# A change to a kernel

A Trainium2 kernel in raw Bass. Each change is traced through the code before it is run; then its result is given, and at the end why.

## The inputs

From the reference program:

~~~python
D_MODEL = 1024
BATCH = 1
SEQ = 256
DEPTH = 2
MEM_LEN = 256
POOL_WIDTH = D_MODEL // 2
POOL_GROUPS = 4
POOL_WINDOWS = (2, 4, 8, 16)
POOL_GROUP_IN = POOL_WIDTH // POOL_GROUPS
POOL_GROUP_OUT = D_MODEL // POOL_GROUPS
CONV_WIDTH = D_MODEL // 2
CONV_KERNEL = 31
IN_COLS = POOL_WIDTH + 2 * CONV_WIDTH + 2 * D_MODEL
N_XHEADS = 4
XHEAD_DIM = D_MODEL // N_XHEADS
D_FF = 2816
N_EXPERTS = 8
TOP_K = 2
N_DENSE = (DEPTH + 1) // 2
N_MOE = DEPTH // 2
EPS = 1e-6
kernel_name = "hybrid_pool_conformer_xattn_moe_trunk"
_drawn_inputs = setup_inputs
def setup_inputs(seed: int = 0) -> dict:
    key = jax.random.key(seed)
    ks = iter(jax.random.split(key, 32))
    f32 = jnp.float32
    def w(shape, fan_in):
        return jax.random.normal(next(ks), shape, f32) * (fan_in ** -0.5)
    def gain(shape):
        return 1.0 + 0.01 * jax.random.normal(next(ks), shape, f32)
    def bias(shape):
        return 0.01 * jax.random.normal(next(ks), shape, f32)
    return {
        "x": jax.random.normal(next(ks), (BATCH, SEQ, D_MODEL), f32),
        "mem": jax.random.normal(next(ks), (BATCH, MEM_LEN, D_MODEL), f32),
        "g_mix": gain((DEPTH, D_MODEL)),
        "w_in": w((DEPTH, D_MODEL, IN_COLS), D_MODEL),
        "w_pool": w((DEPTH, POOL_GROUPS, POOL_GROUP_IN, POOL_GROUP_OUT), POOL_GROUP_IN),
        "pool_scale": 1.0 + 0.02 * jax.random.normal(next(ks), (DEPTH, D_MODEL), f32),
        "w_dw": w((DEPTH, CONV_KERNEL, 1, CONV_WIDTH), CONV_KERNEL),
        "b_dw": bias((DEPTH, CONV_WIDTH)),
        "conv_ln_g": gain((DEPTH, CONV_WIDTH)),
        "conv_ln_b": bias((DEPTH, CONV_WIDTH)),
        "w_conv_out": w((DEPTH, CONV_WIDTH, D_MODEL), CONV_WIDTH),
        "w_mix_out": w((DEPTH, D_MODEL, D_MODEL), D_MODEL),
        "g_xattn": gain((DEPTH, D_MODEL)),
        "g_mem": gain((DEPTH, D_MODEL)),
        "w_xq": w((DEPTH, D_MODEL, D_MODEL), D_MODEL),
        "w_xkv": w((DEPTH, D_MODEL, 2 * D_MODEL), D_MODEL),
        "w_xo": w((DEPTH, D_MODEL, D_MODEL), D_MODEL),
        "g_ffn": gain((DEPTH, D_MODEL)),
        "w_ffn_gu": w((N_DENSE, D_MODEL, 2 * D_FF), D_MODEL),
        "w_ffn_down": w((N_DENSE, D_FF, D_MODEL), D_FF),
        "w_router": w((N_MOE, D_MODEL, N_EXPERTS), D_MODEL),
        "b_router": bias((N_MOE, N_EXPERTS)),
        "w_moe_gu": w((N_MOE, N_EXPERTS, D_MODEL, 2 * D_FF), D_MODEL),
        "w_moe_down": w((N_MOE, N_EXPERTS, D_FF, D_MODEL), D_FF),
        "g_final": gain((D_MODEL,)),
    }
def setup_inputs(seed=0):
    import zlib
    import numpy as np
    out = dict(_drawn_inputs(seed))
    spreads = {}
    factors = {'g_mix': 3.067,
     'conv_ln_g': 6.317,
     'conv_ln_b': 4.026,
     'g_xattn': 8.0,
     'g_mem': 8.0,
     'g_final': 185.002,
     'g_ffn': 8.0,
     'b_router': 64.0}
    for name, (base, spread) in spreads.items():
        noise = np.random.default_rng([zlib.crc32(name.encode()), seed]).standard_normal(out[name].shape)
        drawn = base * np.exp(spread * noise) if base else spread * noise
        out[name] = jnp.asarray(drawn.astype(out[name].dtype))
    for name, factor in factors.items():
        out[name] = (out[name] * factor).astype(out[name].dtype)
    return out
~~~

## The kernel

This version passes the check below. Parts that the changes do not touch are left out, as marked.

~~~python
from contextlib import ExitStack
import concourse.bass as bass
from concourse import mybir
F32 = mybir.dt.float32
F32R = mybir.dt.float32r
I32 = mybir.dt.int32
ALU = mybir.AluOpType
ACT = mybir.ActivationFunctionType
X_AXIS = mybir.AxisListType.X
P = 128
EPS = 1e-6
UNIT = 2048
# ... lines 13 to 18 left out
        self.of = {}
        self.before = {}
        self.last = [None] * 8
    def add(self, label, bank):
        self.used[bank] += 1
        assert label not in self.of, label
        self.of[label] = (bank, self.used[bank])
        self.before[label], self.last[bank] = self.last[bank], label
# ... lines 27 to 49 left out
def trunk(nc, x, mem, g_mix, w_in, w_pool, pool_scale, w_dw, b_dw, conv_ln_g, conv_ln_b, w_conv_out,
          w_mix_out, g_xattn, g_mem, w_xq, w_xkv, w_xo, g_ffn, w_ffn_gu, w_ffn_down, w_router,
          b_router, w_moe_gu, w_moe_down, g_final, out):
    DEPTH, D = g_mix.shape
    S = x.shape[1]
    KC = D // P
    NT = S // P
    CW = w_dw.shape[3]
    CC = CW // P
# ... lines 59 to 67 left out
    NE = w_moe_gu.shape[1]
# ... lines 69 to 78 left out
    def norm_id(kind, L):
        return {"mix": (0, 4), "mem": (1, 1), "xattn": (2, 5), "ffn": (3, 6), "final": (7, 7)}[kind][L]
    def plan_norm(kind, L, at=(4, 5, 6, 7), pieces=range(4)):
# ... lines 82 to 85 left out
    for (kind, L, j) in units:
        if kind in ("a", "b"):
# ... lines 88 to 100 left out
        elif kind in ("mix", "xo") and j % 2 == 0:
# ... lines 102 to 117 left out
        if (kind, j) in (("mix", 2), ("q", 0)):
# ... lines 119 to 121 left out
        if (kind, L, j) in (("xo", 1, 3), ("gu", 0, 0)):
# ... lines 123 to 131 left out
        if kind == "gu" and j % 2 == 1:
            plan.add(("hT", L, j // 2), 2)
            if j == 1:
                for t in range(NT):
                    for n in range(2):
                        plan.add(("ffn", L, n, t), 4 + 2 * n + t)
# ... lines 138 to 140 left out
    plan.add(("logits",), 5)
    plan.add(("rank",), 2)
    plan.add(("count",), 3)
    GATHER_BANK = (5, 6, 0, 1)
    for b in range(4):
# ... lines 146 to 153 stand in the diff
            per.add(("hT", b - 1), 2)
# ... lines 155 to 166 stand in the diff
        def sem(name):
            return ctx.enter_context(nc.semaphore(name))
        bank = [ctx.enter_context(nc.psum_tensor(f"bank{b}", [P, 512], F32)) for b in range(8)]
        bank_full = [sem(f"bank_full{b}") for b in range(8)]
        arena = sb("arena", [P, RING_M * UNIT])
# ... lines 172 to 204 left out
        xs = sb("xs", [P, NT, D])
        xn = sb("xn", [P, NT, D])
        XH = sb("XH", [P, KC, S], F32R)
        XL = sb("XL", [P, KC, S], F32R)
# ... lines 209 to 214 left out
        SH = sb("SH", [P, CC, S], F32R)
        SL = sb("SL", [P, CC, S], F32R)
        yh = SH[:, :, :].rearrange("p (n a) s -> p n (a s)", n=2)
        yl = SL[:, :, :].rearrange("p (n a) s -> p n (a s)", n=2)
# ... lines 219 to 222 left out
        PM = sh[:, 3, :].rearrange("p (t s) -> p t s", t=NT)
        hTh = sb("hTh", [P, 2, S], F32R)
        hTl = sb("hTl", [P, 2, S], F32R)
        PMr = hTh[:, 1, :].rearrange("p (t s) -> p t s", t=NT)
        PT = hTl[:, 1, :]
        ident = sb("ident", [P, P])
        upper = sb("upper", [P, P])
        ones = sb("ones", [P, P])
        iota = sb("iota", [P, P])
# ... lines 232 to 238 left out
        wr = sb("wr", [P, KC, NE])
        wrh = sb("wrh", [P, KC, NE], F32R)
        wrl = sb("wrl", [P, KC, NE], F32R)
        brow = sb("brow", [1, NE])
        bias = sb("bias", [P, NE])
        lgT = sb("lgT", [NE, S])
        rq = sb("rq", [P, NT])
        unused = sb("unused", [P, 4])
        lg = sb("lg", [P, 9, NT, NE])
        LOG, F1, L2, F2, SEL, COM, TMP, PRI, SC = (lg[:, i] for i in range(9))
        m12 = sb("m12", [P, 8, NT])
# ... lines 250 to 255 stand in the diff
        GC = {"mix": 0, "xattn": DEPTH * KC, "mem": 2 * DEPTH * KC, "ffn": 3 * DEPTH * KC}
        PS0 = 4 * DEPTH * KC
        BD0 = PS0 + DEPTH * KC
        LG0 = BD0 + DEPTH * CC
        LB0 = LG0 + DEPTH * CC
# ... lines 261 to 267 left out
        raw_landed = [sem(f"raw_landed{s}") for s in range(RING_M)]
        hi_ready, lo_ready, unit_used = sem("hi_ready"), sem("lo_ready"), sem("unit_used")
        x_in = [sem(f"x_in{t}") for t in range(NT)]
        mem_in_s, rows_in, router_in, grow_in, gfin_in = (sem(n) for n in (
            "mem_landed", "rows_in", "router_in", "grow_in", "gfin_in"))
        c_id0, c_id, c_one, c_iota, c_cnt0, c_cnt, c_pad, vec_ready = (sem(n) for n in (
            "const_zeroed", "const_ident", "const_ones", "const_iota", "count_iota", "count_ready",
            "pads_zero", "vec_ready"))
        c_half = sem("const_minus_half")
        sq_done, var_ready, rstd_ready, xn_ready, ht_hi, ht_lo = (sem(n) for n in (
            "sq_done", "var_ready", "rstd_ready", "xn_ready", "ht_hi", "ht_lo"))
        mT_hi, mT_lo, sig_b, cu_ready, gate_ready, pu_ready = (sem(n) for n in (
            "mT_hi", "mT_lo", "sig_b", "cu_ready", "gate_ready", "pu_ready"))
        pool_step, pooled_hi, pooled_lo, zp_ready, conv_step = (sem(n) for n in (
            "pool_step", "pooled_hi", "pooled_lo", "zpool_ready", "conv_step"))
        cen_ready, csq_ready, cvar, cstd, crstd, cnorm, csilu, s_hi, s_lo = (sem(n) for n in (
            "conv_centred", "conv_squared", "conv_var", "conv_std", "conv_rstd", "conv_normed", "conv_silu",
            "s_hi", "s_lo"))
        zc_ready, z_ready, z_hi, z_lo, x_add, kT_ready, v_ready, qT_ready = (sem(n) for n in (
            "zc_ready", "z_ready", "z_hi", "z_lo", "x_add", "kT_ready", "v_ready", "qT_ready"))
        mx_ready, nmx_ready, p_exp, rden, p_norm, pT_ready, o_hi, o_lo = (sem(n) for n in (
            "mx_ready", "nmx_ready", "p_exp", "rden", "p_norm", "pT_ready", "o_hi", "o_lo"))
        silu_done, h_ready, hT_hi, hT_lo = (sem(n) for n in ("silu_done", "h_ready", "hT_hi", "hT_lo"))
# ... lines 291 to 296 stand in the diff
        ROUTE_DIFF, ROUTE_RANK, ROUTE_COUNT = 10, 13, 16
        POOL_STEPS = 2 + 5 * CC
        def full(label):
            b, k = plan.of[label]
            return bank_full[b], k
        def mfull(label, it):
            b, k = per.of[label]
            return bank_full[b], it * per.used[b] + (base[b] + k)
        def bk(label):
            return bank[(plan.of.get(label) or per.of.get(label))[0]]
# ... lines 307 to 325 left out
        for (kind, j) in moe:
# ... lines 327 to 339 left out
        XN = {("mix", 0): 0, ("mem", 0): 1, ("mix", 1): 2, ("ffn", 1): 3}
        def xadd(L, stage, i):
            return 12 * L + {"mix": 0, "xo": 4, "ffn": 8}[stage] + i + 1
        def read(label):
# ... lines 344 to 358 left out
            return {
# ... lines 360 to 367 left out
                "cout": lambda b: (zc_ready, 4 * L + b + 1),
# ... lines 369 to 374 left out
                "hT": lambda b: (hT_lo, b + 1),
            }[kind](*r[1:])
        def mread(label, back, it):
            kind, *r = label
            s, n, k = {
                "gu": lambda b: (h_ready, NB, 2 * NB + b + 1),
# ... lines 381 to 387 stand in the diff
        def wsrc(kind, L, j):
            if kind in ("a", "b", "pin", "gate"):
                c0 = {"pin": 0, "a": CW, "b": 2 * CW, "gate": 3 * CW}[kind] + j * 256
                return w_in[L].rearrange("(k p) n -> p k n", p=P)[:, :, c0:c0 + 256]
# ... lines 392 to 398 left out
            if kind in ("mix", "xo", "v"):
                w = {"mix": w_mix_out, "xo": w_xo, "v": w_xkv}[kind]
                c0 = (D if kind == "v" else 0) + (j // 2) * 512
# ... lines 402 to 408 left out
        def wdst(kind, slot):
# ... lines 410 to 414 left out
            if kind == "gu":
                return r.rearrange("p (k s f) -> p k s f", k=4, s=2)
            if kind == "down":
                return r.rearrange("p (k n) -> p k n", k=2)
# ... lines 419 to 424 stand in the diff
        @block.sync
        def _(sp):
            for t in range(NT):
                sp.dma_start(xs[:, t, :], x[0].rearrange("(t p) d -> p t d", p=P)[:, t]).then_inc(x_in[t], 16)
# ... lines 429 to 434 left out
            sp.dma_start(rows[0:TAPS * CC, 1:1 + DEPTH, :],
# ... lines 436 to 461 left out
            for i in (0, 3, 1, 4, 5, 2, *range(6, RING_M)):
                if i < RING_A:
                    sp.wait_ge(lo_ready, last_dense[i] + 1)
                elif i == RING_A:
                    sp.wait_ge(s_lo, CC * DEPTH)
                    sp.wait_ge(o_lo, 4 * DEPTH)
# ... lines 468 to 471 left out
            sp.wait_ge(nit_ready, 1)
# ... lines 473 to 477 left out
            for i in range(2):
                sp.wait_ge(lo_ready, n * NM + (NA + i - RING_M + 1))
                sp.sem_inc(raw_landed[i], 32)
            for t in range(NT):
                sp.wait_ge(out_ready, t + 1)
                sp.dma_start(out[0].rearrange("(t p) d -> p t d", p=P)[:, t], xn[:, t]).then_inc(stored, 16)
# ... lines 484 to 487 left out
        for n, (kind, L, j) in enumerate(units):
# ... lines 489 to 492 left out
        for i, (kind, j) in enumerate(moe):
# ... lines 494 to 496 left out
        def _(pool):
            g = nc.gpsimd
            g.memset(ident[:, :], 0.0).then_inc(c_id0, 1)
# ... lines 500 to 502 left out
            g.affine_select(out=ident[:, :], in_=ident[:, :], compare_op=ALU.not_equal, fill=1.0, base=0,
                            pattern=[[-1, P]], channel_multiplier=1).then_inc(c_id, 1)
            g.affine_select(out=upper[:, :], in_=upper[:, :], compare_op=ALU.is_gt, fill=0.0, base=0,
                            pattern=[[1, P]], channel_multiplier=-1).then_inc(c_id, 1)
            g.iota(iota[:, :], pattern=[[1, P]], base=1, channel_multiplier=0,
                   allow_small_or_imprecise_dtypes=True).then_inc(c_iota, 1)
            g.iota(m16[:, :, :], pattern=[[0, CC], [1, PPAD]], base=1, channel_multiplier=0,
                   allow_small_or_imprecise_dtypes=True).then_inc(c_cnt0, 1)
            g.memset(cu[:, :, 0:PAD], 0.0).then_inc(c_pad, 1)
            g.memset(pu[:, :, 0:PPAD], 0.0).then_inc(c_pad, 1)
# ... lines 513 to 518 stand in the diff
                pool.wait_ge(var_ready, N + 1)
                g.tensor_tensor(rs[:, N, :], vv[:, N, :], mhalf[:, :], ALU.pow).then_inc(rstd_ready, 1)
            rstd(norm_id("mix", 0))
            rstd(norm_id("mem", 0))
            for L in range(DEPTH):
# ... lines 524 to 539 left out
                for c in range(CC):
                    w, w0 = views[c + 1]
                    g.tensor_tensor(m16[:, c, :], w[:, c - w0, PPAD:2 * PPAD], icnt[:, c, :],
                                    ALU.mult).then_inc(pool_step, 1)
                    g.tensor_scalar(w[:, c - w0, 2 * PPAD:], w[:, c - w0, 2 * PPAD:], 1.0 / WINDOWS[c], None,
                                    ALU.mult).then_inc(pool_step, 1)
                pool.wait_ge(pool_step, o + 2 + 3 * CC)
                for c in range(CC):
                    w, w0 = views[c + 1]
                    g.tensor_tensor(w[:, c - w0, PPAD:2 * PPAD], m16[:, c, :], pu[:, c, PPAD:2 * PPAD],
                                    ALU.subtract).then_inc(pool_step, 1)
                    g.tensor_tensor(w[:, c - w0, 2 * PPAD:], w[:, c - w0, 2 * PPAD:], pu[:, c, 2 * PPAD:],
                                    ALU.subtract).then_inc(pool_step, 1)
                rstd(norm_id("xattn", L))
# ... lines 554 to 559 stand in the diff
            a = nc.scalar
            def hi(n):
                if n >= NA:
                    i = n - NA
                    act.wait_ge(raw_landed[i % RING_M], landed_base[i % RING_M] + moe_landed[i])
# ... lines 565 to 569 left out
                a.activation(WH[:, n % HL, 0:width(n)], s[:, 0:width(n)], ACT.Copy).then_inc(hi_ready, 1)
            def squares(N, src, pieces, ready):
                for i, (m, t) in enumerate(pieces):
                    act.wait_ge(*ready(i, t))
                    ms = slice(m * 512, m * 512 + 512)
                    a.activation(xn[:, t, ms], src[:, t, ms], ACT.Square, scale=D ** -0.5,
                                 accum_out=ss[:, N, t, m:m + 1]).then_inc(sq_done, 1)
            BY_HALF = [(m, t) for m in range(2) for t in range(NT)]
            BY_TILE = [(m, t) for t in range(NT) for m in range(2)]
            def norm_hi(kind, L, pieces=range(4)):
                N = norm_id(kind, L)
# ... lines 581 to 590 left out
            def v_copies(L, m):
                for t in range(NT):
                    act.wait_ge(*full(("v", L, m, t)))
                    a.activation(v_sb[:, t, m * 512:m * 512 + 512], bk(("v", L, m, t))[:, :],
                                 ACT.Copy).then_inc(v_ready, 1)
            def copy_hi(out, in_, full_label, s):
                act.wait_ge(*full(full_label))
                a.activation(out, in_, ACT.Copy).then_inc(s, 1)
# ... lines 599 to 606 left out
            for n, (kind, L, j) in enumerate(units):
# ... lines 608 to 622 left out
                if kind == "pin":
                    act.wait_ge(*full(("pin", L, j)))
                    if L:
                        act.wait_ge(s_lo, CC * L)
                    a.activation(pu[:, 2 * j:2 * j + 2, PPAD:PPAD + S],
                                 bk(("pin", L, j))[:, :].rearrange("p (c s) -> p c s", c=2),
                                 ACT.Copy).then_inc(pu_ready, 1)
# ... lines 630 to 634 left out
                if (kind, L, j) in (("b", 0, 1), ("gu", 0, 5)):
                    ML = 0 if kind == "b" else 1
                    act.wait_ge(ht_hi, 4 * norm_id("mem", 0) + 4)
# ... lines 638 to 640 left out
                if kind == "gate" and j == 5:
                    act.wait_ge(pool_step, POOL_STEPS * (L + 1))
                    a.activation(SH[:, 0:4:2, :], s1[:, 0:4:2, PPAD:PPAD + S], ACT.Copy).then_inc(pooled_hi, 1)
# ... lines 644 to 683 left out
                if kind == "q":
                    act.wait_ge(*full(("q", L, j)))
                    a.activation(qT[:, 2 * j:2 * j + 2, :],
                                 bk(("q", L, j))[:, :].rearrange("p (c s) -> p c s", c=2),
                                 ACT.Copy).then_inc(qT_ready, 1)
# ... lines 689 to 697 left out
                if (kind, L, j) == ("xo", 1, 0):
                    act.dma_start(gain_rows, g_ffn[1:2, :].to_broadcast([P, D])).then_inc(grow_in, 16)
                    act.wait_ge(router_in, 16)
                    a.activation(wrh[:, :, :], wr[:, :, :], ACT.Copy).then_inc(wr_hi, 1)
                if (kind, j) == ("v", 3):
                    v_copies(L, 1)
                    for h in range(NH):
                        act.wait_ge(*full(("pT", L, h)))
                        a.activation(pT[:, 2 * h:2 * h + 2, :],
                                     bk(("pT", L, h))[:, :].rearrange("p (c s) -> p c s", c=2),
                                     ACT.Copy).then_inc(pT_ready, 1)
                    for h in range(NH):
                        act.wait_ge(*full(("pv", L, h)))
                        a.activation(XH[:, 2 * h:2 * h + 2, :],
                                     bk(("pv", L, h))[:, :].rearrange("p (c s) -> p c s", c=2),
                                     ACT.Copy).then_inc(o_hi, 1)
                if (kind, L, j) == ("xo", 1, 3):
                    act.wait_ge(*full(("logitsT",)))
                    a.activation(lgT[:, :], bk(("logitsT",))[0:NE, 0:S], ACT.Copy).then_inc(lgT_ready, 1)
                    def xn_hi(t):
                        act.wait_ge(xn_ready, 2 * XN["ffn", 1] + t + 1)
                        a.activation(xnh[:, t], xn[:, t], ACT.Copy).then_inc(xnh_ready, 1)
# ... lines 720 to 726 left out
                if kind == "gu" and j % 2 == 1:
                    act.wait_ge(rstd_ready, norm_id("ffn", 0) + 1)
                    for t in range(NT):
# ... lines 730 to 732 left out
                        a.activation(sg[:, t, :], bk(("gu", L, j // 2, t))[:, 0:FB], ACT.Silu,
                                     scale=rs[:, norm_id("ffn", 0), t:t + 1]).then_inc(silu_done, 1)
                    if j == 1:
                        act.wait_ge(*full(("hT", L, 0)))
                        a.activation(hTh[:, :, :], bk(("hT", L, 0))[:, :].rearrange("p (c s) -> p c s", c=2),
                                     ACT.Copy).then_inc(hT_hi, 1)
                if kind == "down" and j < NB - 1:
                    act.wait_ge(*full(("hT", L, j + 1)))
                    a.activation(hTh[:, :, :], bk(("hT", L, j + 1))[:, :].rearrange("p (c s) -> p c s", c=2),
                                 ACT.Copy).then_inc(hT_hi, 1)
# ... lines 743 to 746 left out
            def gather_hi(banks, at_full):
                for b in banks:
                    act.wait_ge(*at_full(b))
                    a.activation(XH[:, 2 * b:2 * b + 2, 0:P], gathered(b), ACT.Copy).then_inc(g_hi, 1)
            gather_hi(range(4), lambda b: full(("gather", b)))
            act.wait_ge(nit_ready, 1)
            n = act.value_load(n_it[0:1, 0:1], min_val=NE, max_val=2 * NE)
            with act.Fori(0, n) as it:
                act.wait_ge(tab_ready, it + 1)
                a.activation(cnts[:, 3:4], cnts[:, 2:3], ACT.Silu).then_inc(tab_ready, 1)
                def hi_m(i):
# ... lines 758 to 761 left out
                    a.activation(WH[:, (NA + i) % HL, :], raw[s], ACT.Copy).then_inc(hi_ready, 1)
                def hT_hi_m(b):
                    act.wait_ge(*mfull(("hT", b), it))
                    a.activation(hTh[:, 0, :], bank[2][:, 0:2 * P], ACT.Copy).then_inc(hT_hi, 1)
                for i, (kind, j) in enumerate(moe):
                    hi_m(i + 2)
                    b = j // 2
                    if kind == "gu" and j % 2 == 0 and b >= 1:
# ... lines 770 to 796 stand in the diff
            dve.wait_ge(c_cnt0, 1 + CC)
            v.reciprocal(icnt[:, :, :], m16[:, :, :]).then_inc(c_cnt, 1)
            def lo(n):
                dve.wait_ge(hi_ready, n + 1)
                s = raw[n % RING_A] if n < NA else raw[(n - NA) % RING_M]
                w = width(n)
                v.tensor_tensor(WL[:, n % HL, 0:w], s[:, 0:w], WH[:, n % HL, 0:w].bitcast(F32),
                                ALU.subtract).then_inc(lo_ready, 1)
# ... lines 805 to 808 left out
            def norm_scale(N, src):
                norm_var(N)
                dve.wait_ge(rstd_ready, N + 1)
                for t in range(NT):
                    v.tensor_scalar(xn[:, t], src[:, t], rs[:, N, t:t + 1], None, ALU.mult).then_inc(xn_ready, 1)
            def norm_lo(kind, L, pieces=range(4)):
                N = norm_id(kind, L)
# ... lines 816 to 824 left out
            def conv_taps(L, count):
                for _ in range(count):
# ... lines 827 to 832 left out
                    if k == 0:
                        if c % 2 == 0:
                            dve.wait_ge(cu_ready, 2 * L + half + 1)
                        v.tensor_scalar(acc[:, c, :], cu[:, c, 0:S], tap(L, 0, c), col(BD0, L, CC, c),
                                        ALU.mult, ALU.add).then_inc(conv_step, 1)
                    else:
                        dve.wait_ge(conv_step, conv_n[0] - 1)
                        v.scalar_tensor_tensor(acc[:, c, :], cu[:, c, k:k + S], tap(L, k, c), acc[:, c, :],
                                               ALU.mult, ALU.add).then_inc(conv_step, 1)
                    conv_n[0] += 1
            def add_x(L, stage, kind, halves):
                for m in halves:
                    for t in range(NT):
                        label = (kind, L, m, t)
                        dve.wait_ge(*full(label))
                        v.tensor_tensor(xs[:, t, m * 512:m * 512 + 512], xs[:, t, m * 512:m * 512 + 512],
                                        bk(label)[:, :], ALU.add).then_inc(x_add, 1)
# ... lines 850 to 852 left out
            v.tensor_copy(vec[:, 0:VROWS], bank[0][:, 0:VROWS]).then_inc(c_cnt, 1)
            v.tensor_copy(bias[:, :], bank[0][:, 504:504 + NE]).then_inc(c_cnt, 1)
            v.tensor_copy(vec[:, VROWS:], bank[0][:, P:P + DEPTH * TAPS * CC]).then_inc(vec_ready, 1)
# ... lines 856 to 859 left out
            for n, (kind, L, j) in enumerate(units):
                if n < NA - 1 and (kind, j) not in (("cout", 1), ("q", 0)):
                    lo(n + 2)
                if (kind, L, j) == ("a", 0, 0):
                    norm_scale(norm_id("mem", 0), mem_in)
                    dve.sem_inc(ht_lo, 4)
                if kind == "b":
# ... lines 867 to 869 left out
                    v.tensor_tensor(cu[:, 2 * j:2 * j + 2, PAD:PAD + S],
                                    bk(("a", L, j))[:, :].rearrange("p (c s) -> p c s", c=2), sg,
                                    ALU.mult).then_inc(cu_ready, 1)
# ... lines 873 to 940 left out
                if (kind, j) == ("q", 1):
                    N = norm_id("xattn", L)
# ... lines 943 to 986 left out
                if (kind, L, j) == ("xo", 1, 3):
                    N = norm_id("ffn", 1)
# ... lines 989 to 1007 left out
                if kind == "down" and j < NB - 1:
                    dve.wait_ge(hT_hi, j + 2)
                    v.tensor_tensor(hTl[:, :, :], bank[2][:, :].rearrange("p (c s) -> p c s", c=2),
                                    hTh[:, :, :].bitcast(F32), ALU.subtract).then_inc(hT_lo, 1)
                if kind == "down" and j == NB - 1:
                    for t in range(NT):
                        for m in range(2):
                            label = ("ffn", L, m, t)
                            dve.wait_ge(*full(label))
                            xv = xs[:, t, m * 512:m * 512 + 512]
                            v.tensor_tensor(xv, xv, bk(label)[:, :], ALU.add).then_inc(x_add, 1)
# ... lines 1019 to 1033 left out
            def priorities(src, m):
                for t in range(NT):
                    v.scalar_tensor_tensor(SC[:, t, :], src[:, t, :], m12[:, m, t:t + 1], PRI[:, t, :],
                                           ALU.is_equal, ALU.mult).then_inc(route, 1)
# ... lines 1038 to 1046 left out
            v.tensor_tensor(m12[:, 2, :], m12[:, 1, :], m12[:, 0, :], ALU.subtract).then_inc(route, 1)
# ... lines 1048 to 1061 left out
            ins.then_inc(PMr_ready, 1)
            for t in range(NT):
                ins = v.tensor_scalar(PM[:, t, :], iota[:, :], slotT[:, t, 0:1], None, ALU.is_equal)
            ins.then_inc(PM_ready, 1)
            for t in range(NT):
                dve.wait_ge(xnh_ready, t + 1)
                v.tensor_tensor(xnl[:, t], xn[:, t], xnh[:, t].bitcast(F32),
                                ALU.subtract).then_inc(xnl_ready, 1)
# ... lines 1070 to 1075 left out
            v.tensor_scalar(n_it[:, :], cnts[0:1, 1:2], float(NE), None, ALU.add).then_inc(nit_ready, 1)
            lo(NA + 1)
            def select():
                for t in range(NT):
                    ins = v.tensor_scalar(PM[:, t, :], iota[:, :], cur[:, 0, t:t + 1], None, ALU.is_equal)
                ins.then_inc(PM_ready, 1)
            def gather_lo(banks, want):
                for b in banks:
                    dve.wait_ge(g_hi, want(b))
                    v.tensor_tensor(XL[:, 2 * b:2 * b + 2, 0:P], gathered(b),
                                    XH[:, 2 * b:2 * b + 2, 0:P].bitcast(F32), ALU.subtract).then_inc(g_lo, 1)
            gather_lo(range(4), lambda b: b + 1)
            dve.wait_ge(ex_ready, 1)
            link(v.tensor_scalar(m12[:, 6, :], m12[:, 3, :], 1.0, None, ALU.add))
            link(v.reciprocal(m12[:, 6, :], m12[:, 6, :]))
            link(v.tensor_tensor(m12[:, 7, :], m12[:, 3, :], m12[:, 6, :], ALU.mult))
            link(v.tensor_tensor(COM, F1, wide(6), ALU.mult))
            link(v.tensor_tensor(TMP, F2, wide(7), ALU.mult))
# ... lines 1094 to 1102 stand in the diff
                    v.tensor_tensor(WL[:, (NA + i) % HL, :], raw[(i % NM) % RING_M],
                                    WH[:, (NA + i) % HL, :].bitcast(F32), ALU.subtract).then_inc(lo_ready, 1)
                def hT_lo_m(b):
                    dve.wait_ge(hT_hi, it * NB + (NB + b + 1))
                    v.tensor_tensor(hTl[:, 0, :], bank[2][:, 0:2 * P], hTh[:, 0, :].bitcast(F32),
                                    ALU.subtract).then_inc(hT_lo, 1)
# ... lines 1109 to 1114 stand in the diff
                        dve.wait_ge(silu_done, it * NB + (2 * NB + b + 1))
                        v.tensor_tensor(hh[:, 0, :], sg[:, 0, :], bank[b % 2][:, FB:2 * FB],
                                        ALU.mult).then_inc(h_ready, 1)
                    if kind == "gu" and j == 2 * 4 + 1:
                        v.tensor_copy(cur[:, 0, :], slotT[:, :, bass.ds(it + 1, 1)].rearrange("p t o -> p (t o)")
                                      ).then_inc(cur_ready, 1)
# ... lines 1121 to 1144 stand in the diff
            dve.wait_ge(gfin_in, 16)
            for t in range(NT):
                v.scalar_tensor_tensor(xn[:, t, :], xs[:, t, :], rs[:, N, t:t + 1], gain_rows, ALU.mult,
                                       ALU.mult).then_inc(out_ready, 1)
        @block.tensor
        def _(pe):
            te = nc.tensor
            def claim(label):
                if plan.before[label]:
                    pe.wait_ge(*read(plan.before[label]))
                return bank[plan.of[label][0]]
            def done(ins, label):
                ins.then_inc(bank_full[plan.of[label][0]], 1)
            def mm3(out, ah, al, bh, bl, start, stop):
                te.matmul(out, ah, bh, start=start, stop=False)
                te.matmul(out, ah, bl, start=False, stop=False)
# ... lines 1161 to 1177 left out
            def x_T(kind, L, stage, m):
                N, pieces = norm_id(kind, L), (2 * m, 2 * m + 1)
                ps = {b: claim(("norm", N, b)) for b in pieces}
                for t in range(NT):
                    pe.wait_ge(x_add, xadd(L, stage, 2 * m + t))
# ... lines 1183 to 1216 left out
            def q_part(L, j, c, chunks):
# ... lines 1218 to 1221 left out
                for k in chunks:
                    if (j, c) == (0, 0):
                        pe.wait_ge(ht_lo, 4 * norm_id("xattn", L) + k // 2 + 1)
# ... lines 1225 to 1228 left out
            def token_major(n, kind, L, j, left_h, left_l, ready=None):
# ... lines 1230 to 1233 left out
                for t in range(NT):
                    label = (kind, L, m, t)
                    ps = claim(label) if kh == 0 else bk(label)
                    ts = slice(t * P, t * P + P)
# ... lines 1238 to 1247 left out
            for n, (kind, L, j) in enumerate(units):
# ... lines 1249 to 1305 left out
                elif kind == "gu":
# ... lines 1307 to 1310 left out
                    for t in range(NT):
                        label = ("gu", L, b, t)
                        ps = claim(label) if j % 2 == 0 else bk(label)
                        ts = slice(t * P, t * P + P)
# ... lines 1315 to 1326 left out
                elif kind == "down":
# ... lines 1328 to 1331 left out
                    for t in range(NT):
                        for m in range(2):
                            label = ("ffn", L, m, t)
                            ps = claim(label) if j == 0 else bk(label)
                            for k in range(2):
                                ts = slice(t * P, t * P + P)
# ... lines 1338 to 1388 left out
            N = norm_id("ffn", 1)
# ... lines 1390 to 1398 left out
            x_T("ffn", 1, "xo", 1)
# ... lines 1400 to 1402 left out
            for t in range(NT):
                ins = te.transpose(ps[:, t * NE:t * NE + NE], lgT[:, t * P:t * P + P], ident[0:NE, 0:NE])
            done(ins, ("logits",))
            pe.wait_ge(sel_ready, 5)
            ps = claim(("rank",))
            te.matmul(ps[:, 0:NE], upper[:, :], SEL[:, 0, :], start=True, stop=True)
            te.matmul(ps[:, NE:2 * NE], ones[:, :], SEL[:, 0, :], start=True, stop=False)
            done(te.matmul(ps[:, NE:2 * NE], upper[:, :], SEL[:, 1, :], start=False, stop=True), ("rank",))
# ... lines 1411 to 1416 stand in the diff
                    o = bank[GATHER_BANK[b]][:, c * 2 * P:c * 2 * P + 2 * P].rearrange("p (a s) -> p a s", a=2)
                    for i, (src, t) in enumerate(((xnh, 0), (xnh, 1), (xnl, 0), (xnl, 1))):
                        if first and b == 0 and c == 0 and i >= 2:
                            pe.wait_ge(xnl_ready, t + 1)
                        ins = te.matmul(o, src[:, t, k * P:k * P + P],
                                        PMr[:, t, :].unsqueeze(1).to_broadcast([P, 2, P]), start=(i == 0),
                                        stop=(i == 3))
                ins.then_inc(bank_full[GATHER_BANK[b]], 1)
            pe.wait_ge(xnh_ready, NT)
            pe.wait_ge(PMr_ready, 1)
            for b in range(4):
                claim(("gather", b))
                gather(b, True)
            pe.wait_ge(nit_ready, 1)
# ... lines 1431 to 1447 stand in the diff
                for i, (kind, j) in enumerate(moe):
                    if kind == "gu" and j == 0:
                        pe.wait_ge(g_lo, it * 4 + 4)
                    if kind == "down":
                        pe.wait_ge(hT_lo, it * NB + (NB + j + 1))
                    pe.wait_ge(lo_ready, it * NM + (NA + i + 1))
                    wh, wl = WH[:, (NA + i) % HL, :], WL[:, (NA + i) % HL, :]
                    if kind == "gu":
# ... lines 1456 to 1462 stand in the diff
                                      kk == 0, kk == KC - 1)
                        if j % 2:
# ... lines 1465 to 1475 stand in the diff
                                ins = mm3(ps[:, :], hTh[:, 0, ks], hTl[:, 0, ks], wh[:, k, ms], wl[:, k, ms],
                                          j == 0 and k == 0, j == NB - 1 and k == 1)
                            if j == NB - 1:
                                done_m(ins, ("y", m))
# ... lines 1480 to 1508 stand in the diff
def kernel(**inputs):
    import numpy as np
    import concourse.bacc as bacc
    from concourse.bass_utils import run_bass_kernel_spmd
    nc = bacc.Bacc("TRN2", target_bir_lowering=False, num_devices=1)
    arrays, args = {}, []
    for name in _INS:
        a = np.ascontiguousarray(inputs[name])
        arrays[f"in_{name}"] = a
        args.append(nc.dram_tensor(f"in_{name}", a.shape, mybir.dt.from_np(a.dtype), kind="ExternalInput").ap())
    out = nc.dram_tensor("out", inputs["x"].shape, F32, kind="ExternalOutput").ap()
# ... lines 1520 to 1522 left out
~~~

## The check

Each version is built for the chip and then run in the instruction-level simulator with its race detector on. The run must end, and the outputs must be finite and agree with the reference within bounds. A version can fail by a data race, a semaphore race, a deadlock, NaN or inf, wrong values, a read of memory that it has not written, or a refusal by the build. The simulator fills memory that was never written with NaN and refuses most reads of bytes that still belong to an earlier tile.

## Change 1, to the kernel above

~~~diff
--- before.py
+++ after.py
@@ -146,8 +146,13 @@
         plan.add(("gather", b), GATHER_BANK[b])
     base = list(plan.used)
     per = BankPlan()
+    SC_BANK = (5, 6, 7, 2)
+    ROWS_BANK = (5, 6)
     for b in range(NB):
         per.add(("gu", b), b % 2)
+        if b == 0:
+            for r in range(4):
+                per.add(("scatter", r), SC_BANK[r])
         if b == 1:
             per.add(("PT",), 7)
         if b:
@@ -155,12 +160,10 @@
         if b == 1:
             per.add(("y", 0), 3)
             per.add(("y", 1), 4)
+    per.add(("idx",), 7)
     per.add(("hT", NB - 1), 2)
-    for b in range(4):
-        per.add(("gather", b), GATHER_BANK[b])
-    SC_BANK = (7, 2, 5, 6)
-    for r in range(4):
-        per.add(("scatter", r), SC_BANK[r])
+    for b in range(2):
+        per.add(("rowsT", b), ROWS_BANK[b])
     with ExitStack() as ctx:
         def sb(name, shape, dt=F32):
             return ctx.enter_context(nc.sbuf_tensor(name, shape, dt))
@@ -250,6 +253,10 @@
         slotT = sb("slotT", [P, NT, 2 * NE + 1])
         combT = sb("combT", [P, NT, 2 * NE])
         cur = sb("cur", [P, 2, NT])
+        tokid = sb("tokid", [P, NT])
+        idx = sb("idx", [P, 1], I32)
+        xrows = nc.dram_tensor("xrows", [S, D], F32).ap()
+        xg = xn[:, 0, :]
         cnts = sb("cnts", [P, 4])
         n_it = sb("n_it", [1, 1], I32)
         smx = sb("smx", [P, 3, 8])
@@ -291,6 +298,8 @@
         tab_ready, xnh_ready, xnl_ready, wr_hi, wr_lo, route, ex_ready, sel_ready = (sem(n) for n in (
             "table_ready", "xnh_ready", "xnl_ready", "wr_hi", "wr_lo", "route", "ex_ready", "sel_ready"))
         zero_ready, rq_ready, lgT_ready = sem("zero_ready"), sem("rq_ready"), sem("lgT_ready")
+        tok_ready, xrows_out, idx_ready, xg_in = (sem(n) for n in (
+            "token_ids", "xrows_stored", "idx_ready", "rows_gathered"))
         nit_ready, cur_ready, PM_ready, PMr_ready, PT_ready, g_hi, g_lo, y_hi, y_lo, out_ready, stored = (
             sem(n) for n in ("nit_ready", "cur_ready", "PM_ready", "PMr_ready", "PT_ready", "gather_hi",
                              "gather_lo", "y_hi", "y_lo", "out_ready", "stored"))
@@ -381,7 +390,8 @@
                 "hT": lambda b: (hT_lo, NB, NB + b + 1),
                 "PT": lambda: (PT_ready, 1, 1),
                 "y": lambda m: (y_lo, 2, 2 + m + 1),
-                "gather": lambda b: (g_lo, 4, 4 + b + 1),
+                "idx": lambda: (idx_ready, 1, 1),
+                "rowsT": lambda b: (g_lo, 2, 4 + b + 1),
                 "scatter": lambda q: (x_add, 4, xadd(1, "ffn", q)),
             }[kind](*r)
             return s, it * n + (k - n * back)
@@ -419,6 +429,8 @@
             return r.rearrange("p (k n) -> p k n", k=4)
         def gathered(b):
             return bank[GATHER_BANK[b]][:, :].rearrange("p (c s) -> p c s", c=2)[:, :, 0:P]
+        def rows_T(b):
+            return bank[ROWS_BANK[b]][:, :].rearrange("p (c s) -> p c s", c=4)
         def width(n):
             return 1024 if n < NA and units[n][0] == "wpool" else UNIT
         block = ctx.enter_context(nc.Block())
@@ -513,6 +525,8 @@
             pool.wait_ge(c_cnt0, 1)
             for c, w in enumerate(WINDOWS):
                 g.tensor_scalar(m16[:, c, :], m16[:, c, :], float(w), None, ALU.min).then_inc(c_cnt0, 1)
+            g.iota(tokid[:, :], pattern=[[P, NT]], base=0, channel_multiplier=1,
+                   allow_small_or_imprecise_dtypes=True).then_inc(tok_ready, 1)
             g.memset(mhalf[:, :], -0.5).then_inc(c_half, 1)
             pool.wait_ge(c_half, 1)
             def rstd(N):
@@ -554,6 +568,18 @@
                 rstd(norm_id("ffn", L))
                 if L == 0:
                     rstd(norm_id("mix", 1))
+            pool.wait_ge(xn_ready, 2 * XN["ffn", 1] + NT)
+            g.dma_start(xrows.rearrange("(t p) d -> p t d", p=P), xn[:, :, :]).then_inc(xrows_out, 16)
+            pool.wait_ge(xnh_ready, NT)
+            pool.wait_ge(xnl_ready, NT)
+            pool.wait_ge(nit_ready, 1)
+            n = pool.value_load(n_it[0:1, 0:1], min_val=NE, max_val=2 * NE)
+            with pool.Fori(0, n) as it:
+                pool.wait_ge(idx_ready, it + 1)
+                pool.wait_ge(g_lo, it * 2 + 4)
+                pool.wait_ge(xrows_out, 16)
+                g.indirect_dma_start(xg, None, xrows[:, :], bass.IndirectOffsetOnAxis(idx[:, 0:1], 0)
+                                     ).then_inc(xg_in, 16)
             rstd(norm_id("final", 0))
         @block.scalar
         def _(act):
@@ -770,27 +796,27 @@
                         hT_hi_m(b - 1)
                     if kind == "gu" and j == 3:
                         act.wait_ge(*mfull(("PT",), it))
+                        act.wait_ge(x_add, it * 4 + xadd(1, "ffn", 3))
                         a.activation(PT, bank[7][:, 0:S], ACT.Copy).then_inc(PT_ready, 1)
                     if kind == "gu" and j % 2 == 1:
                         act.wait_ge(*mfull(("gu", b), it))
                         act.wait_ge(h_ready, it * NB + (2 * NB + b))
                         a.activation(sg[:, 0, :], bank[b % 2][:, 0:FB], ACT.Silu).then_inc(silu_done, 1)
-                    if kind == "gu" and j == 2 * 8 + 1:
-                        act.wait_ge(PM_ready, it + 2)
-                        a.activation(PMr, PM, ACT.Copy).then_inc(PMr_ready, 1)
                     if kind == "down" and j == NB - 2:
                         hT_hi_m(NB - 1)
-                        gather_hi((0, 1), lambda b: mfull(("gather", b), it))
+                        for b in range(2):
+                            act.wait_ge(*mfull(("rowsT", b), it))
+                            a.activation(XH[:, 4 * b:4 * b + 4, 0:P], rows_T(b), ACT.Copy).then_inc(g_hi, 1)
                     if kind == "down" and j == NB - 1:
                         for m in range(2):
                             act.wait_ge(*mfull(("y", m), it))
                             a.activation(yh[:, m, :], bank[3 + m][:, :], ACT.Copy).then_inc(y_hi, 1)
-                        gather_hi((2, 3), lambda b: mfull(("gather", b), it))
             act.wait_ge(h_ready, n * NB + 2 * NB)
             act.wait_ge(PM_ready, n + 1)
+            act.wait_ge(idx_ready, n)
             act.dma_start(gain_rows, g_final.rearrange("(o d) -> o d", o=1).to_broadcast([P, D])
                           ).then_inc(gfin_in, 16)
-            squares(norm_id("final", 0), xs, BY_HALF, lambda i, t: (x_add, n * 4 + xadd(1, "ffn", i - 4)))
+            squares(norm_id("final", 0), xs, BY_HALF, lambda i, t: (x_add, n * 4 + xadd(1, "ffn", i)))
         @block.vector
         def _(dve):
             v = nc.vector
@@ -1094,9 +1120,21 @@
             for c in range(2):
                 v.tensor_tensor(combT[:, :, c * NE:c * NE + NE], COM, TMP, ALU.add).then_inc(route, 1)
             dve.wait_ge(route, rt[0] + 2)
-            dve.sem_inc(y_lo, 2)
+            dve.wait_ge(s_lo, CC * DEPTH)
+            dve.wait_ge(zc_ready, 4 * DEPTH)
+            v.memset(SH[:, :, :].bitcast(F32), 0.0).then_inc(y_lo, 1)
+            v.memset(SL[:, :, :].bitcast(F32), 0.0).then_inc(y_lo, 1)
+            v.memset(PT.bitcast(F32), 0.0).then_inc(PT_ready, 1)
+            v.memset(cur[:, 1, :], 0.0).then_inc(cur_ready, 1)
             dve.wait_ge(nit_ready, 1)
             n = dve.value_load(n_it[0:1, 0:1], min_val=NE, max_val=2 * NE)
+            def scatter_add(it):
+                for r in range(4):
+                    m, t = divmod(r, 2)
+                    dve.wait_ge(*mfull(("scatter", r), it))
+                    xv = xs[:, t, m * 512:m * 512 + 512]
+                    v.scalar_tensor_tensor(xv, bank[SC_BANK[r]][:, :], cur[:, 1, t:t + 1], xv,
+                                           ALU.mult, ALU.add).then_inc(x_add, 1)
             with dve.Fori(0, n) as it:
                 def lo_m(i):
                     dve.wait_ge(hi_ready, it * NM + (NA + i + 1))
@@ -1109,6 +1147,9 @@
                 for i, (kind, j) in enumerate(moe):
                     lo_m(i + 2)
                     b = j // 2
+                    if kind == "gu" and j == 0:
+                        dve.wait_ge(cur_ready, it * 2 + 1)
+                        scatter_add(it)
                     if kind == "gu" and j % 2 == 0 and b >= 1:
                         hT_lo_m(b - 1)
                     if kind == "gu" and j % 2 == 1:
@@ -1121,24 +1162,25 @@
                         v.tensor_copy(cur[:, 1, :], combT[:, :, bass.ds(it, 1)].rearrange("p t o -> p (t o)")
                                       ).then_inc(cur_ready, 1)
                     if kind == "gu" and j == 2 * 7 + 1:
-                        dve.wait_ge(cur_ready, it * 2 + 2)
-                        dve.wait_ge(PT_ready, it + 1)
+                        dve.wait_ge(cur_ready, it * 2 + 3)
+                        dve.wait_ge(PT_ready, it + 2)
                         select()
+                    if kind == "gu" and j == 2 * 9 + 1:
+                        dve.wait_ge(*mfull(("idx",), it))
+                        v.tensor_copy(idx[:, :], bank[7][:, 0:1]).then_inc(idx_ready, 1)
                     if kind == "down" and j == NB - 2:
                         hT_lo_m(NB - 1)
-                        gather_lo((0, 1), lambda b: it * 4 + (4 + b + 1))
+                        for b in range(2):
+                            dve.wait_ge(g_hi, it * 2 + (4 + b + 1))
+                            v.tensor_tensor(XL[:, 4 * b:4 * b + 4, 0:P], rows_T(b),
+                                            XH[:, 4 * b:4 * b + 4, 0:P].bitcast(F32),
+                                            ALU.subtract).then_inc(g_lo, 1)
                     if kind == "down" and j == NB - 1:
                         for m in range(2):
                             dve.wait_ge(y_hi, it * 2 + (m + 1))
                             v.tensor_tensor(yl[:, m, :], bank[3 + m][:, :], yh[:, m, :].bitcast(F32),
                                             ALU.subtract).then_inc(y_lo, 1)
-                        gather_lo((2, 3), lambda b: it * 4 + (4 + b + 1))
-                        for r in range(4):
-                            m, t = divmod(r, 2)
-                            dve.wait_ge(*mfull(("scatter", r), it))
-                            xv = xs[:, t, m * 512:m * 512 + 512]
-                            v.scalar_tensor_tensor(xv, bank[SC_BANK[r]][:, :], cur[:, 1, t:t + 1], xv,
-                                                   ALU.mult, ALU.add).then_inc(x_add, 1)
+            scatter_add(n)
             N = norm_id("final", 0)
             norm_var(N)
             dve.wait_ge(rstd_ready, N + 1)
@@ -1411,6 +1453,7 @@
             ps = claim(("count",))
             te.matmul(ps[:, 0:NE], ones[:, :], SEL[:, 0, :], start=True, stop=False)
             done(te.matmul(ps[:, 0:NE], ones[:, :], SEL[:, 1, :], start=False, stop=True), ("count",))
+            pe.wait_ge(tok_ready, 1)
             def gather(b, first=False):
                 for c in range(2):
                     k = 2 * b + c
@@ -1431,17 +1474,26 @@
             for b in (2, 3, 4, 7):
                 pe.wait_ge(*read(plan.last[b]))
             n = pe.value_load(n_it[0:1, 0:1], min_val=NE, max_val=2 * NE)
+            def claim_m(label, it):
+                prev = per.before[label]
+                back = prev is None
+                pe.wait_ge(*mread(prev or per.last[per.of[label][0]], back, it))
+                return bank[per.of[label][0]]
+            def done_m(ins, label):
+                ins.then_inc(bank_full[per.of[label][0]], 1)
+            def scatter(it):
+                pe.wait_ge(PT_ready, it + 1)
+                for r in range(4):
+                    m, t = divmod(r, 2)
+                    pe.wait_ge(y_lo, it * 2 + (m + 1))
+                    ps = claim_m(("scatter", r), it)
+                    ts = slice(t * P, t * P + P)
+                    te.matmul(ps[:, :], PT[:, ts], yh[:, m, :], start=True, stop=False)
+                    done_m(te.matmul(ps[:, :], PT[:, ts], yl[:, m, :], start=False, stop=True), ("scatter", r))
             with pe.Fori(0, n) as it:
-                def claim_m(label):
-                    prev = per.before[label]
-                    back = prev is None
-                    pe.wait_ge(*mread(prev or per.last[per.of[label][0]], back, it))
-                    return bank[per.of[label][0]]
-                def done_m(ins, label):
-                    ins.then_inc(bank_full[per.of[label][0]], 1)
                 def hT_m(b):
                     pe.wait_ge(h_ready, it * NB + (2 * NB + b + 1))
-                    ps = claim_m(("hT", b))
+                    ps = claim_m(("hT", b), it)
                     for c in range(2):
                         ins = te.transpose(ps[:, c * P:c * P + P], hh[:, 0, c * P:c * P + P], ident[:, :])
                     done_m(ins, ("hT", b))
@@ -1456,7 +1508,7 @@
                         b = j // 2
                         wh = wh.rearrange("p (k n) -> p k n", k=4)
                         wl = wl.rearrange("p (k n) -> p k n", k=4)
-                        ps = claim_m(("gu", b)) if j % 2 == 0 else bank[b % 2]
+                        ps = claim_m(("gu", b), it) if j % 2 == 0 else bank[b % 2]
                         for k in range(4):
                             kk = 4 * (j % 2) + k
                             ins = mm3(ps[:, :], XH[:, kk, 0:P], XL[:, kk, 0:P], wh[:, k, :], wl[:, k, :],
@@ -1465,11 +1517,13 @@
                             done_m(ins, ("gu", b))
                         else:
                             ins.then_inc(unit_used, 1)
+                        if j == 0:
+                            scatter(it)
                     else:
                         wh = wh.rearrange("p (k n) -> p k n", k=2)
                         wl = wl.rearrange("p (k n) -> p k n", k=2)
                         for m in range(2):
-                            ps = claim_m(("y", m)) if j == 0 else bank[3 + m]
+                            ps = claim_m(("y", m), it) if j == 0 else bank[3 + m]
                             ms = slice(m * 512, m * 512 + 512)
                             for k in range(2):
                                 ks = slice(k * P, k * P + P)
@@ -1480,29 +1534,29 @@
                         if j < NB - 1:
                             ins.then_inc(unit_used, 1)
                     if kind == "gu" and j == 2:
-                        ps = claim_m(("PT",))
+                        ps = claim_m(("PT",), it)
                         for t in range(NT):
                             ins = te.transpose(ps[:, t * P:t * P + P], PM[:, t, :], ident[:, :])
                         done_m(ins, ("PT",))
                     if kind == "gu" and j % 2 == 0 and j:
                         hT_m(j // 2 - 1)
+                    if kind == "gu" and j == 2 * 9:
+                        pe.wait_ge(PM_ready, it + 2)
+                        ps = claim_m(("idx",), it)
+                        for t in range(NT):
+                            ins = te.matmul(ps[:, 0:1], PM[:, t, :], tokid[:, t:t + 1], start=t == 0,
+                                            stop=t == NT - 1)
+                        done_m(ins, ("idx",))
                     if kind == "down" and j == NB - 2:
                         hT_m(NB - 1)
-                        pe.wait_ge(PMr_ready, it + 2)
+                        pe.wait_ge(xg_in, it * 16 + 16)
                         for b in range(2):
-                            claim_m(("gather", b))
-                            gather(b)
-                for b in (2, 3):
-                    claim_m(("gather", b))
-                    gather(b)
-                pe.wait_ge(PT_ready, it + 1)
-                for r in range(4):
-                    m, t = divmod(r, 2)
-                    pe.wait_ge(y_lo, it * 2 + (2 + m + 1))
-                    ps = claim_m(("scatter", r))
-                    ts = slice(t * P, t * P + P)
-                    te.matmul(ps[:, :], PT[:, ts], yh[:, m, :], start=True, stop=False)
-                    done_m(te.matmul(ps[:, :], PT[:, ts], yl[:, m, :], start=False, stop=True), ("scatter", r))
+                            ps = claim_m(("rowsT", b), it)
+                            for c in range(4):
+                                ins = te.transpose(ps[:, c * P:c * P + P],
+                                                   xg[:, (4 * b + c) * P:(4 * b + c) * P + P], ident[:, :])
+                            done_m(ins, ("rowsT", b))
+            scatter(n)
 _INS = ["x", "mem", "g_mix", "w_in", "w_pool", "pool_scale", "w_dw", "b_dw", "conv_ln_g", "conv_ln_b",
         "w_conv_out", "w_mix_out", "g_xattn", "g_mem", "w_xq", "w_xkv", "w_xo", "g_ffn", "w_ffn_gu",
         "w_ffn_down", "w_router", "b_router", "w_moe_gu", "w_moe_down", "g_final"]
~~~

### Trace

1. The diff in order.
 - Bank plan: `("scatter", r)` moves to the head of each iteration on banks 5, 6, 7, 2. `("idx",)` is added on bank 7, the four in-loop `gather` labels go, and `("rowsT", 0..1)` arrive on banks 5 and 6.
 - Buffers: `tokid` [128,2] F32, `idx` [128,1] I32, DRAM `xrows` [256,1024], and `xg = xn[:, 0, :]`.
 - Semaphores: `tok_ready`, `xrows_out`, `idx_ready`, `xg_in`.
 - `mread`: `idx` uses (idx_ready, 1, 1); `rowsT` uses (g_lo, 2, 4+b+1) in place of (g_lo, 4, ...).
 - Helper: `rows_T(b)` views a bank as [128,4,128].
 - Pool: iota of `tokid`, a store of `xn` to `xrows`, and a loop of indirect gathers into `xg`.
 - ACT: an `x_add` wait before PT, no `PMr` copy in the loop, `rowsT` copied to XH, and new final counts.
 - DVE: memsets of SH, SL, PT and cur[:,1], `scatter_add(it)` at gu j=0, an `idx` copy, two `g_lo` increments per trip, and `scatter_add(n)` after the loop.
 - PE: `claim_m` takes `it`, `scatter(it)` follows gu j=0, the idx matmul sits at j=18, xg is transposed at down NB-2, and `scatter(n)` follows the loop.

2. Row ids. `pattern=[[P, NT]], base=0, channel_multiplier=1` gives 128t+p, and the store uses `"(t p) d -> p t d"`, so row 128t+p is the same token. The idx matmul sums `PM[:, t, :]` transposed times `tokid[:, t:t+1]` over two t, giving at most 255, which the int32 copy holds. An empty slot yields 0, a valid row, and its PT row is zero. `pe.wait_ge(tok_ready, 1)` precedes the read. In bounds.

3. First-trip seeds. PE's `scatter(0)` with m=0 waits `y_lo >= 1`, which the SH memset alone meets, yet it also reads `yl[:, 0, :]`, that is SL. Can SL still be unwritten? `scatter` begins with `pe.wait_ge(PT_ready, it + 1)`, and value 1 comes only from the PT memset, issued on DVE after the SL memset. The Trainium skill's TensorE and PSUM pages call the VectorE queue strict FIFO and say engine-attached updates fire on completion, so the PT increment follows SL's completion. ACT cannot supply that 1: its PT copy waits `x_add >= 24`, which needs `scatter_add(0)`. This closes.

4. `x_add` counts. Before the loop it stands at 12+4+4 = 20. `scatter_add(0)` makes it 24, and ACT's PT wait at it=0 is `0*4 + xadd(1,"ffn",3)` = 24. After `scatter_add(n)` it is 24+4n, and the last square waits 4n+24. Consistent.

5. `cur_ready`. The memset gives 1 and each trip adds 2. `scatter_add(it)` waits 2it+1, and select waits 2it+3 after both copies of j=9. The post-loop `scatter_add(n)` reads cur[:,1] after the last select's wait for 2n+1. Consistent.

6. `PT_ready` offset. The unchanged mread row `(PT_ready, 1, 1)` gives it+1 for the `idx` claim on bank 7, but the memset shifted the count, so at it=0 that claim is met before ACT has read bank 7. Does PE overwrite it? PE first waits `PM_ready, it + 2`; that increment is `select()`, behind `dve.wait_ge(PT_ready, it + 2)`, which ACT's copy supplies. The same chain protects PM while it is transposed. Closed.

7. Bank claims on trip 0.
 - Bank 5: scatter 0 has no predecessor, so the last is rowsT 0 with back: 0+5-2 = 3 on `g_lo`, which stands at 4 and covers gather 0.
 - Bank 6: waits 4.
 - Bank 7: waits idx_ready >= 0, with the plan's last read awaited by `for b in (2, 3, 4, 7)`.
 - Bank 2: waits hT_lo >= NB.
 - Banks 0 and 1 held gathers 2 and 3; the gu j=0 wait `g_lo >= 4` covers them on trip 0.

8. Indirect gather. Pool waits idx_ready it+1, g_lo 2it+4 and xrows_out 16 before writing `xg`. The xnh and xnl waits protect the earlier readers of xn. Trip 0 therefore needs g_lo 4, which is present. PE waits `xg_in` 16 before transposing. The Trainium skill's DMA page says full multiples of 16 mean landed data, and each trip's DMA is issued only after the previous one was consumed, so two are never in flight on `xg_in`. The idx overwrite on the next trip comes after PE's passed `xg_in` wait. Ordered. Indirect DMA is issued from GpSimd and has no PSUM operand, as that page requires.

9. Trip 0 tail. PE fills rowsT 0 and 1. ACT copies four chunks each to `XH[:, 4*b:4*b+4, 0:P]`, with `g_hi` going 4 to 6. DVE waits g_hi 5 and 6 and raises `g_lo` to 5 and 6. At the end of trip 0, g_lo = 6.

10. All consumers of `g_lo` are compared with the new rate of two per trip. Pool uses `it * 2 + 4` and mread rowsT uses n=2. PE's loop head, printed between two hunks and altered by neither, still reads:
 `if kind == "gu" and j == 0: pe.wait_ge(g_lo, it * 4 + 4)`.
 Trip 0 needs 4 and has 4. Trip 1 needs 8 and has 6. Trip 7 would need 32 against 18. Is there another increment? `gather_lo` now runs only once, before the loop (+4); the removed `gather_lo((0,1))` and `gather_lo((2,3))` gave the old four per trip, and the new loop over `range(2)` gives two. No other printed line increments g_lo.

11. Can DVE advance to trip 1's rowsT and supply 7 and 8? At trip 1, gu j=0, DVE enters `scatter_add(1)` and waits `mfull(("scatter", 0), 1)`. That increment comes from PE's `scatter(1)`, which follows the gu j=0 matmuls and hence the stuck wait. Even past it, rowsT needs PE transposes at down NB-2. Pool waits idx_ready 2, also from PE's idx matmul. ACT's gu and PT copies need PE too. The cycle is closed: PE waits for DVE's g_lo, and DVE waits for PE's bank 5.

12. Is trip 1 always reached? `n_it` is `cnts[0:1, 1:2]` plus `float(NE)`, loaded with `min_val=NE`, so n is at least 8. The input values do not matter.

13. Remaining places on trip 0. PE's `scatter(0)` sits after unit 0 and waits only on the memsets and earlier bank reads. DVE's wait for it at i=0 comes after `lo_m(2)`; the ring waits in `hi_m` are left out, but units 0 and 1 were prepared ahead. The write to XH is ordered after the last gu matmul, because the rowsT transposes come later on PE. yh is overwritten only after `("y", m)`, later on PE than scatter. The `bitcast(F32)` memsets cover F32R buffers; no printed line shows them refused, and the Trainium skill does not say.

14. Weighing. The stale multiplier in `pe.wait_ge(g_lo, it * 4 + 4)` is certain on every schedule and met at the start of the second expert trip. The early-looking y_lo and PT_ready thresholds are both covered by other waits. A build refusal of the F32R memsets or of the indirect operand is only a remote alternative. The forecast is a hang: PE waits for 8 while g_lo rests at 6.

Verdict before the run: it deadlocks (chance of passing: 3 in 100).

### Result

The version deadlocked.

~~~text
DeadlockException: Deadlock detected!
simulate(): machine quiescent with 7 timeline(s) still parked — deadlock:
  Core 0: DVE waits for PE, PE waits for DVE.
  The program has branches, so an instruction said to be still to come may never run.
  Core 0: DVE is stuck at I-3458 (TensorScalarPtr, kernel.py:1136): bank_full5 (Sem105) is 24 and must be >= 25. PE I-8401 (Matmult, kernel.py:1492) adds 1 on each pass of its loop, and PE is stuck in that loop at I-9181; 2 more instructions would add to it.
  Core 0: PE is stuck at I-9181 (FusedRegOps, just before kernel.py:1201): gather_lo (Sem205) is 6 and must be >= 8. DVE I-3716 (TensorTensor, kernel.py:1175) adds 1 on each pass of its loop, and DVE is stuck in that loop at I-3458; 1 more instruction would add to it.
  Core 0: SP is stuck at I-9118 (FusedRegOps, just before kernel.py:468): lo_ready (Sem120) is 143 and must be >= 144. DVE I-3449 (TensorTensor, kernel.py:1141) adds 1 on each pass of its loop, and DVE is stuck in that loop at I-3458; 32 more instructions would add to it.
  Core 0: PL is stuck at I-9152 (FusedRegOps, just before kernel.py:581): idx_ready (Sem197) is 1 and must be >= 2. DVE I-3684 (TensorCopy, kernel.py:1170) adds 1 on each pass of its loop, and DVE is stuck in that loop at I-3458.
  Core 0: ACT is stuck at I-1784 (Activation, kernel.py:788): unit_used (Sem121) is 54 and must be >= 55. PE I-8388 (Matmult, kernel.py:1203) adds 1 on each pass of its loop, and PE is stuck in that loop at I-9181; 20 more instructions would add to it.
~~~

## Why change 1 failed

Another version passed the same check. Against the failing version (the hunks that bear on the fault; 5 others are left out):

~~~diff
--- before.py
+++ after.py
@@ -1499,7 +1501,7 @@
                     done_m(ins, ("hT", b))
                 for i, (kind, j) in enumerate(moe):
                     if kind == "gu" and j == 0:
-                        pe.wait_ge(g_lo, it * 4 + 4)
+                        pe.wait_ge(g_lo, it * 2 + 4)
                     if kind == "down":
                         pe.wait_ge(hT_lo, it * NB + (NB + j + 1))
                     pe.wait_ge(lo_ready, it * NM + (NA + i + 1))
~~~

The diff cuts the in-loop `g_lo` increments from four per trip to two: the in-loop `gather_lo` calls go, and a `for b in range(2)` block ends in `.then_inc(g_lo, 1)`. The `rowsT` row of `mread` and Pool's `it * 2 + 4` follow the new rate. PE's untouched loop head, `pe.wait_ge(g_lo, it * 4 + 4)`, does not.

The pre-loop `gather_lo(range(4), ...)` leaves 4, so trip 0 passes. Trip 0 adds 2, giving 6. Trip 1 asks for 4 + 4 = 8. That is the message's `gather_lo` "is 6 and must be >= 8". DVE enters `scatter_add(1)` and waits for `bank_full5` to reach 25, which only PE's `scatter(1)`, behind the stuck wait, can supply. SP, Pool and ACT wait as a consequence.

In the original kernel the same line was right, because `gather_lo((0, 1))` and `gather_lo((2, 3))` added four per trip. The repair's `pe.wait_ge(g_lo, it * 2 + 4)` cures it: trip 1 then needs exactly 6. The 5 hunks left out are not needed to explain this deadlock.

The rule, from the code and confirmed by the message, is that where a wait is to cover each trip's increments of a semaphore that is not reset between trips, its threshold's per-trip step must equal the amount added per trip. The hang guide of the Trainium skill names unsatisfiable semaphore waits as a cause of hangs, so a chip would hang too (not run).

The trace in hindsight. The forecast was right, for the real cause. Step 10 decided it by setting every consumer of `g_lo` against the new rate; step 11 closed the cycle through `scatter_add(1)`, and step 12 showed that trip 1 always comes. The message repeats 6 against 8, DVE at `bank_full5` and Pool at `idx_ready` 2.

Step 13 rested partly on left-out ring waits in `hi_m`; the run reached trip 1, so trip 0 did not stick there. Its doubt about `bitcast(F32)` memsets is settled for the build, since the program was built and simulated. Step 6's shifted `("PT",)` count is not what the message reports, and the printed hunk does not touch it.

To carry over. When a change alters how many times a loop trip increments a semaphore, compare the per-trip multiplier of every wait on it, including unchanged lines between hunks, and evaluate the second trip, because the first can pass on the pre-loop count.
